# A change to a kernel

A Trainium2 kernel in raw Bass. Each change is traced through the code before it is run; then its result is given, and at the end why.

## The inputs

From the reference program:

~~~python
D_MODEL = 2048
BATCH = 1
SEQ = 512
DEPTH = 1
CHUNK = 64
HEAD_DIM = 64
EPS = 1e-5
A_Q_HEADS = 16
A_KV_HEADS = 4
A_GROUP = A_Q_HEADS // A_KV_HEADS
A_WINDOW = 128
A_PREV_CHUNKS = A_WINDOW // CHUNK - 1
A_WIDTH = A_Q_HEADS * HEAD_DIM
A_KV_WIDTH = A_KV_HEADS * HEAD_DIM
B_HEADS = 16
B_PREV_CHUNKS = 8
B_REL_CLIP = 256
B_WIDTH = B_HEADS * HEAD_DIM
IN_WIDTH = A_WIDTH + 2 * A_KV_WIDTH + 3 * B_WIDTH
D_FF = 4 * D_MODEL
NEG_INF = -1e30
kernel_name = "gated_chunk_hybrid_swa_relbias_encoder"
_drawn_inputs = setup_inputs
def setup_inputs(seed: int = 0) -> dict:
    key = jax.random.key(seed)
    ks = jax.random.split(key, 16)
    f32 = jnp.float32
    def w(k, shape, fan_in):
        return jax.random.normal(k, shape, f32) * (fan_in ** -0.5)
    return {
        "x": jax.random.normal(ks[0], (BATCH, SEQ, D_MODEL), f32),
        "norm_mix_g": 1.0 + 0.05 * jax.random.normal(ks[1], (DEPTH, D_MODEL), f32),
        "w_in": w(ks[2], (DEPTH, D_MODEL, IN_WIDTH), D_MODEL),
        "a_sinks": 0.5 * jax.random.normal(ks[3], (DEPTH, A_KV_HEADS, A_GROUP), f32),
        "b_rel_bias": 0.1 * jax.random.normal(ks[4], (DEPTH, B_HEADS, 2 * B_REL_CLIP + 1), f32),
        "w_branch_a": w(ks[5], (DEPTH, A_WIDTH, D_MODEL), A_WIDTH),
        "w_branch_b": w(ks[6], (DEPTH, B_WIDTH, D_MODEL), B_WIDTH),
        "w_gate": w(ks[7], (DEPTH, D_MODEL, 2 * D_MODEL), D_MODEL),
        "w_out": w(ks[8], (DEPTH, D_MODEL, D_MODEL), D_MODEL),
        "norm_mlp_g": 1.0 + 0.05 * jax.random.normal(ks[9], (DEPTH, D_MODEL), f32),
        "w_mlp_in": w(ks[10], (DEPTH, D_MODEL, D_FF), D_MODEL),
        "w_mlp_out": w(ks[11], (DEPTH, D_FF, D_MODEL), D_FF),
        "norm_final_g": 1.0 + 0.05 * jax.random.normal(ks[12], (D_MODEL,), f32),
    }
def setup_inputs(seed=0):
    import zlib
    import numpy as np
    out = dict(_drawn_inputs(seed))
    spreads = {}
    factors = {'norm_mix_g': 4.055, 'a_sinks': 52.776, 'b_rel_bias': 8.0, 'norm_mlp_g': 2.921}
    for name, (base, spread) in spreads.items():
        noise = np.random.default_rng([zlib.crc32(name.encode()), seed]).standard_normal(out[name].shape)
        drawn = base * np.exp(spread * noise) if base else spread * noise
        out[name] = __import__('jax').numpy.asarray(drawn.astype(out[name].dtype))
    for name, factor in factors.items():
        out[name] = (out[name] * factor).astype(out[name].dtype)
    return out
~~~

## The kernel

This version passes the check below. Parts that the changes do not touch are left out, as marked.

~~~python
from contextlib import ExitStack
import numpy as np
import concourse.bass as bass
from concourse import mybir
F32 = mybir.dt.float32
F32R = mybir.dt.float32r
ALU = mybir.AluOpType
ACT = mybir.ActivationFunctionType
AX = mybir.AxisListType
P = 128
D = 2048
SEQ = 512
CHUNK = 64
DH = 64
A_HEADS, A_KV, B_HEADS = 16, 4, 16
HEADS = A_HEADS + B_HEADS
# ... lines 17 to 23 left out
TT = SEQ // P
CB = 256
KU = 4
QC = 512
# ... lines 28 to 41 left out
OUT_BLOCKS = (0, 4, 1, 5, 2, 6, 3, 7)
# ... lines 43 to 45 left out
BLOCK_OF, SUM_OF = {0: 0, 3: 3, 5: 2}, {1: 0, 4: 1, 2: 2, 6: 3}
# ... lines 47 to 51 left out
BLOCKS = ([("k", "a", 0), ("q", "a", 0), ("v", "a", 0), ("q", "a", 1), ("k", "b", 0), ("q", "a", 2),
           ("v", "b", 0), ("q", "a", 3), ("g", "a", 0), ("g", "b", 0), ("q", "b", 0)]
          + [(kind, "b", g) for g in (1, 2, 3) for kind in "qkv"]
          + [("g", "a", 1), ("g", "b", 1)])
COL0 = {("q", "a"): 0, ("k", "a"): A_WIDTH, ("v", "a"): A_WIDTH + A_KVW,
# ... lines 57 to 66 stand in the diff
    return sum(kind != "g" for kind, _, _ in BLOCKS[:c + 1])
def slot_of(mixer, g):
    return 1 if mixer == "a" else g % 2
def up_place(s, v):
    return UP_ORDER.index((s, v))
# ... lines 72 to 75 left out
def form_places():
    now, spare, places = list(range(FORMS)), list(range(FORMS, FORM_SLOTS)), []
    for _ in range(CHUNKS):
# ... lines 79 to 81 left out
def form_count(c, f):
    return FORMS * c + (FORM_ORDER.index(f) if c else f) + 1
def head_tiles(h):
    if h < A_HEADS:
        places = ((4, 0), (4, P), (5, 0), (5, 2 * P))
        return [(max(0, t * P - CHUNK), P + CHUNK * (t > 0), *places[t], 2 * P * t - (P - CHUNK) * (t > 0))
                for t in range(TT)]
    out, at = [], 0
    for t in range(TT):
        n = (t + 1) * P
        out.append((0, n, *((4, 0), (4, P), (5, 0), (6, 0))[t], at))
        at += n
# ... lines 94 to 108 stand in the diff
    x_tiles = x[0].rearrange("(t p) d -> p t d", p=P)
    x_blocks = x_features.rearrange("(k p) s -> p k s", p=P)
    out_tiles = out[0].rearrange("(t p) d -> p t d", p=P)
    def rows(w):
        return w[0].rearrange("(k p) n -> p k n", p=P)
    win, wga, wba, wbb = rows(w_in), rows(w_gate), rows(w_branch_a), rows(w_branch_b)
    wout = rows(w_out)
    with ExitStack() as ctx:
        def sb(name, shape, dt=F32, into=ctx):
            return into.enter_context(nc.sbuf_tensor(name, shape, dt))
        def sem(name):
            return ctx.enter_context(nc.semaphore(name))
        bank = ctx.enter_context(nc.psum_tensor("bank", [P, 8, 512], F32))
        spare_features = ExitStack()
        sb("spare_pad", [P, 14 * SEQ], F32, spare_features)
        q_twice = sb("q_twice", [P, 2, SEQ], F32R, spare_features)
        spare_features.close()
        stream = sb("stream", [P, TT * D])
        identity = sb("identity", [P, P])
# ... lines 128 to 131 left out
        rms_row = sb("rms_row", [P, SEQ])
        mixers = ExitStack()
# ... lines 134 to 136 left out
        xn_hi = sb("xn_hi", [P, KB, SEQ], F32R, mixers)
        xn_lo = sb("xn_lo", [P, KB, SEQ], F32R, mixers)
        side = sb("side", [P, 4096], F32, mixers)
# ... lines 140 to 152 stand in the diff
        sinks = sb("sinks", [P, A_HEADS], F32, first_phase)
        neg_max = sb("neg_max", [P, TT], F32, first_phase)
        row_max = sb("row_max", [P, TT], F32, first_phase)
        row_sum = sb("row_sum", [P, TT], F32, first_phase)
        sink_exp = sb("sink_exp", [P, TT], F32, first_phase)
        row_inv = sb("row_inv", [P, TT], F32, first_phase)
        first_phase.close()
        at_hi = sb("at_hi", [P, KB, SEQ], F32R, mixers)
        at_lo = sb("at_lo", [P, KB, SEQ], F32R, mixers)
        mixers.close()
        up_phase = ExitStack()
# ... lines 164 to 166 left out
        unused_squares = sb("unused_squares", [P, QC], F32, up_phase)
# ... lines 168 to 242 left out
        def q_parts(h):
            return (q_hi[:, 0, :], q_lo[:, 0, :]) if h >= HEADS - 4 else (q_twice[:, 0, :], q_twice[:, 1, :])
        def q_place(h):
            if h < A_HEADS:
# ... lines 247 to 259 stand in the diff
                r = slice((i % 2) * DH, (i % 2 + 1) * DH)
                return scaled[r], q_hi[r], q_lo[r]
            if kind == "q":
                s = slice(2 * (i % 2), 2 * (i % 2) + 2)
# ... lines 264 to 270 left out
        const_landed = sem("const_landed")
# ... lines 272 to 280 left out
        squared = sem("squared")
# ... lines 282 to 303 left out
        scores_done = sem("scores_done")
        biased = sem("biased")
        max_ready = sem("max_ready")
        exp_done = sem("exp_done")
# ... lines 308 to 314 stand in the diff
        att_lo = sem("att_lo")
        att_ready = sem("att_ready")
        at_hi_done = sem("at_hi_done")
# ... lines 318 to 381 left out
        block = ctx.enter_context(nc.Block())
        @block.sync
        def _(sp):
            def load(b, u, src, width):
# ... lines 386 to 388 left out
                dst = landing[:, s, :].rearrange("p (k n) -> p k n", n=width)
                sp.dma_start(dst, src).then_inc(unit_landed[s], 16)
# ... lines 391 to 393 left out
            def strip(h):
                if h >= 2:
                    sp.wait_ge(biased, TT * (h - 1))
# ... lines 397 to 403 left out
            def load_x(k0, k1, landed):
                sp.dma_start(feat[:, k0:k1, :], x_blocks[:, k0:k1, :]).then_inc(landed, 16)
# ... lines 406 to 410 left out
            for c, (kind, mixer, i) in enumerate(BLOCKS):
                if kind == "g":
                    w, col = wga, (0 if mixer == "a" else D) + i * CB
                else:
                    w, col = win, COL0[kind, mixer] + i * CB
                for u in range(KU):
# ... lines 417 to 425 left out
                    if c == 1:
                        for t in ((0,), (1, 2), (3,), ())[u]:
                            sp.dma_start(x_rows[:, t, :], x_tiles[:, t, :]).then_inc(rows_landed[t], 16)
# ... lines 429 to 431 left out
                    if c == 1 and u == 0:
                        sp.dma_start(identity[:], identity_in).then_inc(const_landed, 16)
                        sp.dma_start(sinks[:], a_sinks.rearrange("o k g -> o (k g)").partition_broadcast(P))\
                            .then_inc(sinks_landed, 16)
                    if c == 1 and u == 3:
                        sp.wait_ge(rel_extended, 1)
                        sp.dma_start(rel_rows, rel_table).then_inc(rel_stored, 16)
                        strip(0)
# ... lines 440 to 446 stand in the diff
                for u in range(2):
                    load(b, 2 + u, wbb[:, KU * u:KU * (u + 1), bass.ds(nb * CB, CB)], CB)
            with sp.Fori(0, LOOP2) as i:
# ... lines 450 to 456 left out
            def store_turned(n):
                c = OUT_BLOCKS[n]
                sp.wait_ge(block_turned, n + 1)
                for f in range(4):
                    part = slice(32 * f, 32 * (f + 1))
                    cols = slice(c * CB + 64 * f, c * CB + 64 * (f + 1))
# ... lines 463 to 505 left out
            def load_raw(i):
                m, j, h = i // PIECES, i % PIECES // 2, i % 2
                src = down_blocks[m // 2, m % 2, BLOCK_OF[j]] if j in BLOCK_OF else down_totals[m // 2, m % 2, SUM_OF[j]]
                sp.dma_start(down_raw[i % RAW_SLOTS], src[:, 2 * h:2 * h + 2, :]).then_inc(down_landed[i % RAW_SLOTS], 16)
            def load_hidden(c, b, dst):
                sp.dma_start(dst, hidden_rows[c, b]).then_inc(blocks_landed[b], 16)
# ... lines 512 to 547 left out
            for t in range(TT):
                for scaled_half, half in ((act_scaled, t // 2), (dve_scaled, 1 - t // 2)):
                    sp.wait_ge(scaled_half, t + 1)
                    cols = slice(half * D // 2, (half + 1) * D // 2)
                    sp.dma_start(out_tiles[:, t, cols], x_tok[:, t, cols]).then_inc(stored, 16)
            sp.wait_ge(stored, 16 * 2 * TT)
        @block.scalar
        def _(act):
            def split(b, u):
# ... lines 557 to 559 left out
                nc.scalar.activation(w_hi[:, u % SPLIT, :], landing[:, u % LAND, :], ACT.Copy).then_inc(unit_hi, 1)
# ... lines 561 to 572 left out
            def rms_to_all():
                act.wait_ge(row_made, 1)
                nc.scalar.activation(rms_row[:], bank[:, SPREAD_BANK, :], ACT.Copy).then_inc(row_ready, 1)
            def evacuate(c):
                kind, mixer, i = BLOCKS[c]
# ... lines 578 to 586 left out
                elif mixer == "b" and i:
                    if kind == "k":
                        act.wait_ge(scores_done, A_HEADS + 4 * (i - 1))
                    else:
                        act.wait_ge(pv_done, A_HEADS + 4 * (i - 1))
                if kind == "k":
                    nc.scalar.activation(k_half((mixer, i), 0, 0), scaled[0:DH, 0:2, :], ACT.Copy)
                    nc.scalar.activation(k_half((mixer, i), 0, 1), scaled[DH:P, 0:2, :], ACT.Copy).then_inc(proj_hi, 1)
                    return
                src, hi, _ = block_parts(c)
                nc.scalar.activation(hi, src, ACT.Copy).then_inc(proj_hi, 1)
            def double_q(h):
                mixer, g = ("a", h // 4) if h < A_HEADS else ("b", (h - A_HEADS) // 4)
# ... lines 600 to 603 left out
                for twice, part in zip(q_parts(h), (q_hi, q_lo)):
                    for half in range(2):
                        ins = nc.scalar.activation(twice[half * DH:(half + 1) * DH], part[r:r + DH, qb, :].bitcast(F32), ACT.Copy)
                ins.then_inc(q_doubled, 1)
            def exponentials(h):
                act.wait_ge(max_ready, h + 1)
                if h < A_HEADS:
                    nc.scalar.activation(sink_exp[:], neg_max[:], ACT.Exp, bias=sinks[:, h:h + 1])
                for t, (_, n, _, _, at) in enumerate(head_tiles(h)):
# ... lines 613 to 626 stand in the diff
                if h >= 2:
                    act.wait_ge(att_ready, h - 1)
                nc.scalar.activation(from_v_lo[o:o + DH, :], bank[DH:P, PV_BANK, :], ACT.Copy)\
                    .then_inc(att_lo, 1)
            def stage(n):
                if n in PV_AT:
                    attended(PV_AT.index(n))
# ... lines 634 to 640 stand in the diff
                    double_q(SCORES_AT.index(n + 1))
            act.dma_start(gains[:], norm_gains).then_inc(gains_landed, 16)
            act.wait_ge(ones_ready, 1)
            nc.scalar.activation(row_sum[:], ones[:, 0:TT], ACT.Copy)
            act.wait_ge(gains_landed, 16)
            for i in range(KB):
                norm_block(i)
                if i == 0:
                    act.wait_ge(start_landed, 16)
                    nc.scalar.activation(w_hi[:, 0, 0:CB], landing[:, 0, 0:CB], ACT.Copy).then_inc(start_hi, 1)
                if i == 1:
                    act.wait_ge(unit_landed[0], 16)
                    nc.scalar.activation(w_hi[:, 0, CB:], landing[:, 0, CB:], ACT.Copy).then_inc(unit_hi, 1)
                if i in (3, 7, 11):
                    split(0, i // 4 + 1)
            for t in range(TT):
                if t != 2:
# ... lines 658 to 666 stand in the diff
            rms_to_all()
            act.wait_ge(sinks_landed, 16)
            for n in range(2 * KU, UNITS1):
# ... lines 670 to 675 left out
            act.wait_ge(scores_done, HEADS)
            def outputs_hi(groups):
                for g in groups:
                    if g == KB // 2 - 1:
                        act.wait_ge(att_ready, HEADS)
                    nc.scalar.activation(at_hi[:, 2 * g:2 * g + 2, :], feat[:, 2 * g:2 * g + 2, :], ACT.Copy)\
# ... lines 682 to 722 left out
            def form_high(kp):
# ... lines 724 to 727 left out
                nc.scalar.activation(form_hi[kp], form_raw[kp][:, 0:FORMS, :], ACT.Copy).then_inc(form_hi_done, 1)
# ... lines 729 to 735 left out
            def up_high(n):
# ... lines 737 to 746 left out
                nc.scalar.activation(up_hi[n % 2], up_raw[n % 3][:, 1:8, :], ACT.Copy).then_inc(up_hi_done, 1)
# ... lines 748 to 753 left out
            def sum_squares(k):
                act.wait_ge(h_back, 16 * TT)
                if k:
                    act.wait_ge(squared, SQUARED_X + k)
                t, q = k % TT, k // TT
                nc.scalar.activation(unused_squares[:], x_tok[:, t, q * QC:(q + 1) * QC], ACT.Square,
                                     accum_out=squares[:, t, q:q + 1]).then_inc(squared, 1)
# ... lines 761 to 825 left out
            def final_scale(t0, group, left):
# ... lines 827 to 829 left out
                for t in (t0, t0 + 1):
                    part = x_tok[:, t, 0:D // 2] if left else x_tok[:, t, D // 2:D]
                    nc.scalar.activation(part, part, ACT.Copy, scale=stat[:, 5, t:t + 1]).then_inc(act_scaled, 1)
# ... lines 833 to 839 left out
        def _(dve):
            steps = [0]
            def step(ins):
                steps[0] += 1
                ins.then_inc(stat_step, 1)
                dve.wait_ge(stat_step, steps[0])
            def split(b, u):
                dve.wait_ge(unit_hi, 4 * b + (u + 1))
                s = u % SPLIT
                nc.vector.tensor_tensor(w_lo[:, s, :], landing[:, u % LAND, :], w_hi[:, s, :].bitcast(F32),
                                        ALU.subtract).then_inc(unit_lo, 1)
            def inverse_rms(t0, t1, squares_count, roots_count):
                dve.wait_ge(squared, squares_count)
# ... lines 853 to 868 left out
            def norm_block(i):
                dve.wait_ge(norm_hi, i + 1)
                nc.vector.scalar_tensor_tensor(out=xn_lo[:, i, :], in0=feat[:, i, :],
                                               scalar=gains[:, 0, i:i + 1], in1=xn_hi[:, i, :].bitcast(F32),
                                               op0=ALU.mult, op1=ALU.subtract).then_inc(norm_lo, 1)
            def by_token(blocks):
                return rms_row[:].unsqueeze(1).broadcast_to([P, blocks, SEQ])
            def scale_block(c):
                kind, mixer, i = BLOCKS[c]
# ... lines 878 to 884 left out
                if kind == "g":
                    ins = nc.vector.tensor_tensor(gate[:, i, "ab".index(mixer)], pair, by_token(2), ALU.mult)
                elif kind == "k":
                    ins = nc.vector.tensor_tensor(scaled[:, 0:2, :], pair, by_token(2), ALU.mult)
                elif kind == "v":
                    ins = nc.vector.tensor_tensor(
# ... lines 891 to 893 left out
                elif mixer == "b":
                    ins = nc.vector.scalar_tensor_tensor(out=scaled[:, 0:2, :], in0=pair, scalar=DH ** -0.5,
                                                         in1=by_token(2), op0=ALU.mult, op1=ALU.mult)
                else:
                    r = (i % 2) * DH
                    for hh in range(4):
                        src = bank[(hh % 2) * DH:(hh % 2 + 1) * DH, 2 * (c % 2) + hh // 2, :]
                        ins = nc.vector.scalar_tensor_tensor(
                            out=scaled[r:r + DH, hh, :], in0=src, scalar=DH ** -0.5,
                            in1=rms_row[r:r + DH, :], op0=ALU.mult, op1=ALU.mult)
                ins.then_inc(scaled_ready, 1)
            def block_lo(c):
# ... lines 906 to 908 left out
                kind, mixer, i = BLOCKS[c]
                if kind == "k":
                    for half in range(2):
                        r = half * DH
                        ins = nc.vector.tensor_tensor(k_half((mixer, i), 1, half), scaled[r:r + DH, 0:2, :],
                                                      k_half((mixer, i), 0, half).bitcast(F32), ALU.subtract)
                    ins.then_inc(proj_ready, 1)
                    return
                src, hi, lo = block_parts(c)
                nc.vector.tensor_tensor(lo, src, hi.bitcast(F32), ALU.subtract).then_inc(proj_ready, 1)
            def biased_scores(h):
                s = h % 2
                dve.wait_ge(strip_landed[s], 16 * (h // 2 + 1))
                if h >= A_HEADS:
                    nc.vector.memset(strips[0:CHUNK, s, 0:CHUNK], MASKED).then_inc(strip_masked, 1)
# ... lines 924 to 930 stand in the diff
                    nc.vector.tensor_tensor_reduce(
                        out=probs[:, at:at + n], in0=bank[:, bk, col:col + n], in1=reverse, scale=1.0,
                        scalar=LOWEST, op0=ALU.add, op1=ALU.max, accum_out=row_max[:, t:t + 1]).then_inc(biased, 1)
                dve.wait_ge(biased, TT * (h + 1))
                if h < A_HEADS:
# ... lines 936 to 939 left out
            def attended(h):
                dve.wait_ge(att_lo, h + 1)
                o = (h % 2) * DH
                nc.vector.tensor_tensor(feat[o:o + DH, h // 2, :], bank[0:DH, PV_BANK, :],
                                        from_v_lo[o:o + DH, :], ALU.add).then_inc(att_ready, 1)
            sum_steps = [0]
            def normalise(h):
                dve.wait_ge(exp_done, TT * (h + 1))
                if h < A_HEADS:
# ... lines 949 to 951 left out
                sum_steps[0] += 1
                nc.vector.reciprocal(row_inv[:], row_max[:] if h < A_HEADS else row_sum[:]).then_inc(sum_step, 1)
                dve.wait_ge(sum_step, sum_steps[0])
# ... lines 955 to 969 stand in the diff
                if i == 0:
                    dve.wait_ge(x_start_landed, 16)
                elif i == 1:
# ... lines 973 to 976 left out
                if i == 0:
                    dve.wait_ge(start_hi, 1)
                    nc.vector.tensor_tensor(w_lo[:, 0, 0:CB], landing[:, 0, 0:CB], w_hi[:, 0, 0:CB].bitcast(F32),
                                            ALU.subtract).then_inc(start_lo, 1)
                if i == 1:
                    dve.wait_ge(unit_hi, 1)
                    nc.vector.tensor_tensor(w_lo[:, 0, CB:], landing[:, 0, CB:], w_hi[:, 0, CB:].bitcast(F32),
                                            ALU.subtract).then_inc(unit_lo, 1)
# ... lines 985 to 1003 left out
            unseen = probs[:, P:P + (TT - 1) * 2 * P].rearrange("p (t n) -> p t n", n=2 * P)
            nc.vector.memset(unseen[:, :, 0:CHUNK], 0.0).then_inc(unseen_zero, 1)
            dve.wait_ge(sinks_landed, 16)
            dve.wait_ge(const_landed, 16)
# ... lines 1008 to 1010 left out
            for n in range(2 * KU, UNITS1 + 1):
                m = n - 2
                head = SCORES_AT.index(m) if m in SCORES_AT else None
                if head is not None:
                    biased_scores(head)
                split(n // 4, n % 4)
# ... lines 1017 to 1027 stand in the diff
                    block_lo(m // KU - 1)
            for g in range(KB // 2):
                if g == 0:
                    dve.wait_ge(pv_done, HEADS - 4)
                if g == 2:
                    split(B2, 1)
                    dve.wait_ge(pv_done, HEADS)
                if g == 4:
                    attended(HEADS - 1)
                    scale_block(N_BLOCKS1 - 1)
                dve.wait_ge(at_hi_done, g + 1)
                nc.vector.tensor_tensor(at_lo[:, 2 * g:2 * g + 2, :], feat[:, 2 * g:2 * g + 2, :],
                                        at_hi[:, 2 * g:2 * g + 2, :].bitcast(F32), ALU.subtract)\
# ... lines 1041 to 1101 left out
            def residual(n):
# ... lines 1103 to 1106 left out
                nc.vector.tensor_tensor(h, h, bank[:, out_pair(n):out_pair(n) + 2, :], ALU.add).then_inc(block_added, 1)
# ... lines 1108 to 1115 left out
            def turn_block(n):
                dve.wait_ge(block_added, n + 1)
                for k in range(2):
                    out = turned_block[n].rearrange("p (t k i) -> p t k i", k=2, i=32)[:, :, k, :]
                    ins = nc.vector.transpose(out, feat[:, 2 * OUT_BLOCKS[n] + k, :])
                ins.then_inc(block_turned, 1)
# ... lines 1122 to 1257 left out
            def add_product(m, j):
# ... lines 1259 to 1269 left out
                for t in range(2):
# ... lines 1271 to 1273 left out
                    elif j == 0:
                        ins = nc.vector.tensor_tensor(first_sum[:, n, t, :], first_sum[:, n, t, :], src, ALU.add)
                    else:
                        row, half, minus = ADDED[j]
                        dst = x_tok[:, 2 * row + t, half * D // 2 + n * QC:half * D // 2 + (n + 1) * QC]
                        ins = nc.vector.scalar_tensor_tensor(
# ... lines 1280 to 1282 left out
            def add_first_sum(m):
                n = m % 2
                dve.wait_ge(evacuated, PIECES * m + 2)
                for row, half, minus in ((0, 1, 1), (1, 0, 0), (1, 1, 1)):
                    for t in range(2):
                        dst = x_tok[:, 2 * row + t, half * D // 2 + n * QC:half * D // 2 + (n + 1) * QC]
# ... lines 1289 to 1349 left out
        def _(pool):
            def add(out, a, b):
                return nc.gpsimd.tensor_tensor(out, a, b, ALU.add)
            def subtract(out, a, b):
                return nc.gpsimd.tensor_tensor(out, a, b, ALU.subtract)
            def form_sums():
                for block_count, part, done in ((8, form_raw_a[:], 0), (12, form_raw_b[:, 0:2], 4)):
                    pool.wait_ge(block_raw, block_count)
                    subtract(part[:, :, 1, :], part[:, :, 7, :], part[:, :, 6, :]).then_inc(form_summed, 1)
                    subtract(part[:, :, 4, :], part[:, :, 0, :], part[:, :, 7, :]).then_inc(form_summed, 1)
                    pool.wait_ge(form_summed, done + 1)
                    subtract(part[:, :, 2, :], part[:, :, 1, :], part[:, :, 0, :]).then_inc(form_summed, 1)
# ... lines 1362 to 1365 left out
                subtract(part[:, :, 4, :], part[:, :, 0, :], part[:, :, 7, :]).then_inc(form_summed, 1)
            def totals(m, part):
                if m < 2:
                    blocks, sums = up_ends[m], up_totals[m]
                else:
                    step = m - 2
                    blocks, sums = down_blocks[step // 2, step % 2], down_totals[step // 2, step % 2]
                def copied(src, dst):
                    pool.dma_start(dst, src).then_inc(totals_copied, 16)
                def added(src, dst):
                    pool.dma_start(dst, src, accum_op=ALU.add, max_dma_last_dim=8192).then_inc(totals_added, 16)
# ... lines 1377 to 1379 left out
                elif part == 1:
                    pool.wait_ge(totals_copied, 16 * (4 * m + 2))
                    added(blocks[1], sums[0])
                    added(blocks[2], sums[1])
# ... lines 1384 to 1386 left out
                elif part == 3:
                    pool.wait_ge(totals_copied, 16 * (4 * m + 3))
                    added(blocks[2], sums[2])
                elif part == 4:
                    pool.wait_ge(totals_added, 16 * (4 * m + 3))
                    copied(sums[2], sums[3])
                else:
# ... lines 1394 to 1399 stand in the diff
            form_sums()
            def block_sum(c, f):
                k = places[c]
                if f == 1:
                    pool.wait_ge(blocks_landed[2], 16 * c + 16)
                    pool.wait_ge(blocks_landed[3], 16 * c + 16)
                    ins = subtract(raw_form[k[1]], token_block[:], raw_form[k[6]])
                elif f == 2:
                    pool.wait_ge(blocks_landed[0], 16 * c + 16)
                    pool.wait_ge(block_summed, 4 * c + 1)
                    ins = subtract(raw_form[k[2]], raw_form[k[1]], raw_form[k[0]])
                elif f == 4:
                    ins = subtract(raw_form[k[4]], raw_form[k[0]], token_block[:])
                else:
                    pool.wait_ge(blocks_landed[1], 16 * c + 16)
                    pool.wait_ge(block_summed, 4 * c + 2)
                    ins = add(raw_form[k[5]], raw_form[k[3]], raw_form[k[2]])
                ins.then_inc(block_summed, 1)
# ... lines 1418 to 1425 left out
        def _(pe):
# ... lines 1427 to 1435 left out
            def first_block():
                for u in range(KU):
# ... lines 1438 to 1444 left out
                    for k in range(KU):
# ... lines 1446 to 1449 left out
                        for nb in range(2):
                            cols = slice(nb * P, (nb + 1) * P)
                            ins = product(bank[:, nb, :], wh[:, k, cols], wl[:, k, cols], xn_hi[:, i, :],
                                          xn_lo[:, i, :], i == 0, i == KB - 1)
                    ins.then_inc(unit_used, 1)
            def features(b, u, pair, k0, first, last, x_hi, x_lo):
# ... lines 1456 to 1459 left out
                for nb in range(2):
                    for k in range(KU):
                        cols = slice(nb * P, (nb + 1) * P)
                        ins = product(bank[:, pair + nb, :], wh[:, k, cols], wl[:, k, cols],
                                      x_hi[:, k0 + k, :], x_lo[:, k0 + k, :],
                                      first and k == 0, last and k == KU - 1)
                ins.then_inc(unit_used, 1)
            def values(b, u, pair):
# ... lines 1468 to 1471 left out
                for k in range(KU):
                    for t in range(TT):
                        cols = slice(t * P, (t + 1) * P)
                        kb = KU * u + k
                        dst = bank[:, pair + t // 2, (t % 2) * CB:(t % 2 + 1) * CB]
                        ins = product(dst, xn_hi[:, kb, cols], xn_lo[:, kb, cols], wh[:, k, :], wl[:, k, :],
                                      kb == 0 and t % 2 == 0, kb == KB - 1, skip_group_check=True)
                ins.then_inc(unit_used, 1)
            def scores(h):
# ... lines 1481 to 1487 stand in the diff
                kb = g // 2 if mixer == "a" else hh // 2
                keys = k_parts[:, slot_of(mixer, g), kb, r // DH, :]
                pe.wait_ge(q_doubled, h + 1)
                for k, query in enumerate(q_parts(h)):
                    for t, (first, n, bk, col, _) in enumerate(head_tiles(h)):
                        ins = nc.tensor.matmul(bank[:, bk, col:col + n], query[:, t * P:(t + 1) * P],
# ... lines 1494 to 1527 stand in the diff
                ins.then_inc(pv_done, 1)
            pe.wait_ge(ones_ready, 1)
            for _ in range(WARM_UP):
                nc.tensor.matmul(bank[:, SPREAD_BANK, 0:P], ones, ones, start=True, stop=True)
            first_block()
            for n in range(KU, UNITS1):
                c, u = n // KU, n % KU
                kind, _, _ = BLOCKS[c]
                if u == 0 and c >= 2:
                    pe.wait_ge(scaled_ready, c - 1)
                if kind == "v":
# ... lines 1539 to 1541 left out
                if n == KU + 2:
                    spread_rms()
                if n in PV_AT:
# ... lines 1545 to 1552 stand in the diff
                    pe.wait_ge(at_lo_done, 2 * u + 2)
                    features(b, u, 0, KU * u, u == 0, u == 1, at_hi, at_lo)
                pe.wait_ge(scaled_ready, 2 * nb + N_BLOCKS1)
# ... lines 1556 to 1576 left out
            for n in range(8):
                if n == 0:
                    pe.wait_ge(att_ready, HEADS)
# ... lines 1580 to 1587 left out
            def up(n, s, v):
# ... lines 1589 to 1593 left out
                for j in range(FORMS):
                    for kk in range(2):
# ... lines 1596 to 1598 left out
                        cols = slice(kk * P, (kk + 1) * P)
                        ins = product(up_products(s, j, j + 1)[:, 0, :], up_hi[n % 2][:, j, cols],
# ... lines 1601 to 1603 left out
                ins.then_inc(up_used, 1)
# ... lines 1605 to 1619 left out
            for i in range(PIECES * STEPS):
# ... lines 1621 to 1627 left out
                for kk in range(2):
                    kb = 2 * h + kk
                    cols = slice(kk * QC, (kk + 1) * QC)
                    for t in range(2):
                        tokens = slice(t * P, (t + 1) * P)
                        ins = product(bank[:, down_bank(m, j) + t, :], form[:, 1, kb, tokens], form[:, 0, kb, tokens],
                                      part[:, 0, cols], part[:, 1, cols], kb == 0 and j < 3, kb == 3,
                                      skip_group_check=True)
                ins.then_inc(piece_used, 1)
# ... lines 1637 to 1678 left out
~~~

## The check

Each version is built for the chip and then run in the instruction-level simulator with its race detector on. The run must end, and the outputs must be finite and agree with the reference within bounds. A version can fail by a data race, a semaphore race, a deadlock, NaN or inf, wrong values, a read of memory that it has not written, or a refusal by the build. The simulator fills memory that was never written with NaN and refuses most reads of bytes that still belong to an earlier tile. The race detector takes semaphore waits and drains, with what follows from them, as order. Queue order serves between TensorE's matmuls and transposes, except in the row-tile case below; on another engine it does not order a compute instruction's write after an earlier compute instruction's read, whatever the distance. It also counts as data races, when nothing orders them, two engines on one PSUM bank and 32-partition quadrant, reads included; two matmuls from different row tiles of one tiling mode into one bank and quadrant; and two Pool instructions in which different Q7 cores both read or both write the same 16 partitions, the cores being counted from each operand's start partition. A wait on an engine's compute instruction covers its earlier compute instructions. Most reads of SBUF or PSUM bytes last written under another tensor's name are refused, padding included.

## Change 1, to the kernel above

~~~diff
--- before.py
+++ after.py
@@ -57,10 +57,9 @@
         ("q", "b"): A_WIDTH + 2 * A_KVW, ("k", "b"): A_WIDTH + 2 * A_KVW + B_WIDTH,
         ("v", "b"): A_WIDTH + 2 * A_KVW + 2 * B_WIDTH}
 UNITS1 = KU * len(BLOCKS)
-SCORES_AT = [13 + 2 * k for k in range(16)] + [46, 48, 51, 53, 56, 59, 62, 65, 68, 71, 74, 76, 78, 81, 83, 85]
-TURN_AT = [n + 1 for n in SCORES_AT]
-PV_AT = [n + 2 for n in SCORES_AT]
-PV_AT[28] = 81
+SCORES_AT = [13 + 2 * k for k in range(16)] + [46, 48, 51, 53, 56, 59, 62, 65, 68, 71, 74, 76, 78, 80, 82, 84]
+TURN_AT = [n + 3 for n in SCORES_AT[:-1]] + [SCORES_AT[-1] + 2]
+PV_AT = [n + 4 for n in SCORES_AT[:-1]] + [SCORES_AT[-1] + 3]
 def block_no(kind, mixer, index):
     return BLOCKS.index((kind, mixer, index))
 def ready_count(c):
@@ -94,15 +93,17 @@
     return out
 def turned_keys(h, t):
     return P * (1 + (t > 0)) if h < A_HEADS else P * (t + 1)
-def bank_end(h, t):
-    tiles = head_tiles(h)
-    return max(i for i in range(TT) if tiles[i][2] == tiles[t][2]) + 1
+def turned_blocks(h):
+    if h < A_HEADS:
+        return [(t, j) for j in range(TT) for t in (j, j + 1) if t < TT]
+    return [(t, j) for j in range(TT) for t in range(j, TT)]
 PV_BANK = 7
 PROBS = sum(n for _, n, _, _, _ in head_tiles(HEADS - 1))
 def build(nc, x, w_in, a_sinks, b_rel_bias, w_branch_a, w_branch_b, w_gate, w_out,
           norm_final_g, x_features, norm_gains, identity_in, alibi_in, up_units, x_turned, up_ends, down_blocks, out):
     rel_rows = nc.dram_tensor("rel_rows", (B_HEADS, REL_ROW), F32, kind="Internal").ap()
     h_rows = nc.dram_tensor("h_rows", (SEQ, D), F32, kind="Internal").ap()
+    turned_probs = nc.dram_tensor("turned_probs", (2, P, PROBS), F32, kind="Internal").ap()
     hidden_rows = nc.dram_tensor("hidden_rows", (CHUNKS, 4, P, 4, CB), F32, kind="Internal").ap()
     up_totals = nc.dram_tensor("up_totals", (2, 4, P, UP_END, CB), F32, kind="Internal").ap()
     down_totals = nc.dram_tensor("down_totals", (CHUNKS, 2, 4, P, 4, QC), F32, kind="Internal").ap()
@@ -140,13 +141,18 @@
         prologue = ExitStack()
         x_rows = sb("x_rows", [P, TT, D], F32, prologue)
         prologue.close()
+        raw_probs = ExitStack()
+        sb("raw_probs_pad", [P, PROBS], F32, raw_probs)
+        pt_raw = sb("pt_raw", [P, PROBS], F32, raw_probs)
+        raw_probs.close()
         first_phase = ExitStack()
+        pt_hi = sb("pt_hi", [P, PROBS], F32R, first_phase)
+        pt_lo = sb("pt_lo", [P, PROBS], F32R, first_phase)
         q_hi = sb("q_hi", [P, 4, SEQ], F32R, first_phase)
         q_lo = sb("q_lo", [P, 4, SEQ], F32R, first_phase)
         k_parts = sb("k_parts", [P, 2, 2, 2, SEQ], F32R, first_phase)
         v_parts = sb("v_parts", [P, 2, TT, 4, 2 * DH], F32R, first_phase)
-        pt_hi = sb("pt_hi", [P, TT, 512], F32R, first_phase)
-        pt_lo = sb("pt_lo", [P, TT, 512], F32R, first_phase)
+        probs_by_block = sb("probs_by_block", [P, PROBS], F32, first_phase)
         probs = sb("probs", [P, PROBS], F32, first_phase)
         strips = sb("strips", [P, 2, STRIP], F32, first_phase)
         from_v_lo = sb("from_v_lo", [P, SEQ], F32, first_phase)
@@ -247,13 +253,27 @@
                 return h // 4 % 2 * DH, h % 4
             g, hh = (h - A_HEADS) // 4, h % 4
             return hh % 2 * DH, 2 * (g % 2) + hh // 2
-        def turned_part(part, h, t):
-            if h >= A_HEADS:
-                return part[:, t, 0:P * (t + 1)]
-            if t == 0:
-                return part[:, 0:1, 0:P]
-            at = 512 * (t - 1) + P
-            return part[:].rearrange("p t n -> p (t n)")[:, at:at + 768].rearrange("p (b n) -> p b n", n=384)[:, :, 0:P]
+        def turned_size(h):
+            return 4 * 32 * len(turned_blocks(h))
+        def keys_first(part, h):
+            return part[:, 0:turned_size(h)].rearrange("p (a b j) -> p a b j", a=4, j=32)
+        def store_probs(queue, h, out):
+            queue.wait_ge(probs_turned, h + 1)
+            if h >= 2:
+                queue.wait_ge(turned_back, 64 * (h - 1))
+            size = turned_size(h)
+            queue.dma_start(turned_probs[h % 2, :, 0:size], probs_by_block[:, 0:size]).then_inc(out, 16)
+        def load_probs(queue, h, out, landed, back):
+            queue.wait_ge(out, landed)
+            if h:
+                queue.wait_ge(pv_done, h)
+            size = turned_size(h)
+            for r in range(4):
+                rows = slice(32 * r, 32 * (r + 1))
+                cols = slice(r * size // 4, (r + 1) * size // 4)
+                src = turned_probs[h % 2, :, cols].rearrange("(a c) n -> c a n", c=32)
+                queue.dma_start(pt_raw[rows, 0:size].rearrange("p (a n) -> p a n", a=4), src)\
+                    .then_inc(back, 16)
         def block_parts(c):
             kind, mixer, i = BLOCKS[c]
             if kind == "q" and mixer == "a":
@@ -308,7 +328,11 @@
         sum_step = sem("sum_step")
         probs_ready = sem("probs_ready")
         unseen_zero = sem("unseen_zero")
-        pt_done = sem("pt_done")
+        probs_turned = sem("probs_turned")
+        turned_out = sem("turned_out")
+        turned_back = sem("turned_back")
+        last_out = sem("last_out")
+        last_back = sem("last_back")
         pt_hi_done = sem("pt_hi_done")
         pt_lo_done = sem("pt_lo_done")
         pv_done = sem("pv_done")
@@ -440,7 +464,14 @@
                         strip(1)
                     if n - 6 in SCORES_AT and SCORES_AT.index(n - 6) + 2 < HEADS:
                         strip(SCORES_AT.index(n - 6) + 2)
+                    if n - 6 in SCORES_AT:
+                        store_probs(sp, SCORES_AT.index(n - 6), turned_out)
+                    if n - 7 in SCORES_AT:
+                        h = SCORES_AT.index(n - 7)
+                        load_probs(sp, h, turned_out, 16 * (h + 1), turned_back)
                     n += 1
+            store_probs(sp, HEADS - 2, turned_out)
+            load_probs(sp, HEADS - 2, turned_out, 16 * (HEADS - 1), turned_back)
             def load_branches(b, nb):
                 for u in range(2):
                     load(b, u, wba[:, KU * u:KU * (u + 1), bass.ds(nb * CB, CB)], CB)
@@ -613,14 +644,13 @@
                     nc.scalar.activation(probs[:, at:at + n], probs[:, at:at + n], ACT.Exp,
                                          bias=neg_max[:, t:t + 1], accum_out=row_sum[:, t:t + 1])\
                         .then_inc(exp_done, 1)
-            def turned_probs(h):
-                for t, (first, n, bk, col, _) in enumerate(head_tiles(h)):
-                    act.wait_ge(pt_done, TT * h + bank_end(h, t))
-                    turned = bank[:, bk, col:col + turned_keys(h, t)]
-                    if h < A_HEADS:
-                        turned = turned.rearrange("p (b n) -> p b n", n=P)
-                    nc.scalar.activation(turned_part(pt_hi, h, t), turned, ACT.Copy)\
-                        .then_inc(pt_hi_done, 1)
+            def turned_high(h):
+                if h < HEADS - 1:
+                    act.wait_ge(turned_back, 64 * (h + 1))
+                else:
+                    act.wait_ge(last_back, 64)
+                size = turned_size(h)
+                nc.scalar.activation(pt_hi[:, 0:size], pt_raw[:, 0:size], ACT.Copy).then_inc(pt_hi_done, 1)
             def attended(h):
                 act.wait_ge(pv_done, h + 1)
                 o = (h % 2) * DH
@@ -634,7 +664,7 @@
                 if n in SCORES_AT:
                     exponentials(SCORES_AT.index(n))
                 if n in TURN_AT:
-                    turned_probs(TURN_AT.index(n))
+                    turned_high(TURN_AT.index(n))
                 if n % KU == 0:
                     evacuate(n // KU - 1)
                 if n + 1 in SCORES_AT:
@@ -658,9 +688,9 @@
                     split(1, (0, 1, None, 2)[t])
                 act.wait_ge(rows_landed[t], 16)
                 for g in (0, 1):
-                    if t >= 2:
-                        act.wait_ge(squared, 2 * t + g - 3)
-                    nc.scalar.activation(pt_hi[:, (2 * t + g) % 4, :], x_rows[:, t, g * QC:(g + 1) * QC], ACT.Square,
+                    if t >= 1:
+                        act.wait_ge(squared, 2 * t + g - 1)
+                    nc.scalar.activation(pt_hi[:, g * QC:(g + 1) * QC], x_rows[:, t, g * QC:(g + 1) * QC], ACT.Square,
                                          accum_out=squares[:, t, g:g + 1]).then_inc(squared, 1)
             roots(0, TT, 1)
             split(1, 3)
@@ -924,7 +954,7 @@
                     dve.wait_ge(strip_masked, h - A_HEADS + 1)
                 dve.wait_ge(scores_done, h + 1)
                 if h:
-                    dve.wait_ge(pt_done, TT * h)
+                    dve.wait_ge(probs_turned, h)
                 for t, (_, n, bk, col, at) in enumerate(head_tiles(h)):
                     part = strips[:, s, 0:n]
                     reverse = bass.AP(part.tensor, part.offset + n - 1, [part.ap[0], [-1, n]])
@@ -955,15 +985,24 @@
                 for t, (_, n, _, _, at) in enumerate(head_tiles(h)):
                     nc.vector.tensor_scalar(probs[:, at:at + n], probs[:, at:at + n], row_inv[:, t:t + 1], None,
                                             ALU.mult).then_inc(probs_ready, 1)
-            def turned_probs(h):
-                for t, (first, n, bk, col, _) in enumerate(head_tiles(h)):
-                    dve.wait_ge(pt_hi_done, TT * h + bank_end(h, t))
-                    turned = bank[:, bk, col:col + turned_keys(h, t)]
-                    if h < A_HEADS:
-                        turned = turned.rearrange("p (b n) -> p b n", n=P)
-                    nc.vector.tensor_tensor(turned_part(pt_lo, h, t), turned, turned_part(pt_hi, h, t).bitcast(F32),
-                                            ALU.subtract)\
-                        .then_inc(pt_lo_done, 1)
+            def turn_probs(h):
+                dve.wait_ge(probs_ready, TT * (h + 1))
+                if h == 0:
+                    dve.wait_ge(unseen_zero, 1)
+                else:
+                    dve.wait_ge(turned_out, 16 * h)
+                blocks = turned_blocks(h)
+                out = probs_by_block[:, 0:turned_size(h)].rearrange("p (r b j) -> p b r j", r=4, j=32)
+                for k, (t, j) in enumerate(blocks):
+                    _, n, _, _, at = head_tiles(h)[t]
+                    start = at + n - turned_keys(h, t) + P * (j if h >= A_HEADS else j - max(t - 1, 0))
+                    ins = nc.vector.transpose(out[:, k], probs[:, start:start + P])
+                ins.then_inc(probs_turned, 1)
+            def turned_low(h):
+                dve.wait_ge(pt_hi_done, h + 1)
+                size = turned_size(h)
+                nc.vector.tensor_tensor(pt_lo[:, 0:size], pt_raw[:, 0:size], pt_hi[:, 0:size].bitcast(F32),
+                                        ALU.subtract).then_inc(pt_lo_done, 1)
             nc.vector.memset(ones, 1.0).then_inc(ones_ready, 1)
             dve.wait_ge(gains_landed, 16)
             for i in range(KB):
@@ -1017,11 +1056,12 @@
                 if n == 2 * KU:
                     block_lo(0)
                 if m in TURN_AT:
-                    turned_probs(TURN_AT.index(m))
+                    turned_low(TURN_AT.index(m))
                 if m in PV_AT:
                     attended(PV_AT.index(m))
                 if head is not None:
                     normalise(head)
+                    turn_probs(head)
                 if m % KU == KU - 1:
                     scale_block(m // KU)
                 if m % KU == 0:
@@ -1394,6 +1434,9 @@
                     pool.wait_ge(totals_copied, 16 * (4 * m + 4))
                     added(blocks[3], sums[3])
             for m in range(2 + STEPS):
+                if m == 9:
+                    store_probs(pool, HEADS - 1, last_out)
+                    load_probs(pool, HEADS - 1, last_out, 16, last_back)
                 pool.wait_ge(unit_used, 12 + 8 * m if m < 10 else 84 + 10 * (m - 9))
                 for part in range(6):
                     totals(m, part)
@@ -1481,7 +1524,7 @@
                 mixer, g = ("a", h // 4) if h < A_HEADS else ("b", (h - A_HEADS) // 4)
                 hh = h % 4
                 if h:
-                    pe.wait_ge(pt_lo_done, TT * h)
+                    pe.wait_ge(biased, TT * h)
                 pe.wait_ge(proj_ready, max(ready_count(block_no(kind, mixer, g if kind == "q" or mixer == "b" else 0))
                                            for kind in "qk"))
                 r, _ = q_place(h)
@@ -1494,34 +1537,21 @@
                                                keys[:, first:first + n], start=col == 0 and k == 0, stop=k == 1,
                                                skip_group_check=True)
                 ins.then_inc(scores_done, 1)
-            def turn_probs(h):
-                if h == 0:
-                    pe.wait_ge(const_landed, 16)
-                    pe.wait_ge(unseen_zero, 1)
-                for t, (_, n, bk, col, at) in enumerate(head_tiles(h)):
-                    pe.wait_ge(probs_ready, TT * h + t + 1)
-                    keys = turned_keys(h, t)
-                    start = at + n - keys
-                    for k in range(keys // P):
-                        ins = nc.tensor.transpose(bank[:, bk, col + k * P:col + (k + 1) * P],
-                                                  probs[:, start + k * P:start + (k + 1) * P], identity[:])
-                    ins.then_inc(pt_done, 1)
             def times_v(h):
                 mixer, g = ("a", 0) if h < A_HEADS else ("b", (h - A_HEADS) // 4)
                 head = h // 4 if h < A_HEADS else h % 4
                 s = slot_of(mixer, g)
                 pe.wait_ge(proj_ready, ready_count(block_no("v", mixer, g)))
-                pe.wait_ge(pt_lo_done, TT * (h + 1))
+                pe.wait_ge(pt_lo_done, h + 1)
                 if h:
                     pe.wait_ge(att_ready, h)
+                blocks = turned_blocks(h)
                 for j in range(TT):
-                    if h < A_HEADS:
-                        n = P + CHUNK * (j < TT - 1)
-                        dst = bank[:, PV_BANK, j * P:j * P + n]
-                    else:
-                        dst = bank[:, PV_BANK, j * P:].rearrange("p (t q) -> p t q", q=P)
+                    at = [k for k, block in enumerate(blocks) if block[1] == j]
+                    k0, k1 = at[0], at[-1] + 1
+                    dst = bank[:, PV_BANK, j * P:(j + k1 - k0) * P].rearrange("p (t a q) -> p t a q", a=4, q=32)
                     for part in (pt_hi, pt_lo):
-                        moving = part[:, j, 0:n] if h < A_HEADS else part[:, j:TT, j * P:(j + 1) * P]
+                        moving = keys_first(part, h)[:, :, k0:k1, :].rearrange("p a t q -> p t a q")
                         ins = nc.tensor.matmul(dst, v_parts[:, s, j, head, :], moving,
                                                start=j == 0 and part is pt_hi,
                                                stop=j == TT - 1 and part is pt_lo, skip_group_check=True)
@@ -1545,8 +1575,6 @@
                     times_v(PV_AT.index(n))
                 if n in SCORES_AT:
                     scores(SCORES_AT.index(n))
-                if n in TURN_AT:
-                    turn_probs(TURN_AT.index(n))
             def branches(b, nb):
                 pe.wait_ge(scaled_ready, 2 * nb + (N_BLOCKS1 - 1))
                 for u in range(2):
~~~

### Trace

1. The diff, hunk by hunk.
- SCORES_AT: the last two entries become 82 and 84. TURN_AT is scores+3 (last +2), PV_AT is scores+4 (last +3).
- `turned_blocks` replaces `bank_end`. New DRAM tensor `turned_probs` (2 slots).
- SBUF: `raw_probs_pad` and `pt_raw` under `raw_probs`, closed. `first_phase` then starts with flat `pt_hi` and `pt_lo`. `probs_by_block` is new.
- Helpers `keys_first`, `store_probs` and `load_probs` replace `turned_part`. Semaphores: probs_turned, turned_out/back, last_out/back replace pt_done.
- SP gains a store and a load per head. Pool does head 31 at m==9.
- ACT: `turned_high`; the squares dump into `pt_hi[:, g*QC:...]`.
- DVE: `turn_probs` (32x32 transposes), `turned_low`, a probs_turned wait.
- PE: transposes removed, scores wait on `biased`, `times_v` takes new operands.

2. Layout arithmetic. PROBS = 128+256+384+512 = 1280 floats = 5120 bytes. Offsets from the `first_phase` base: pt_hi 0–5120, pt_lo 5120–10240, q_hi to 18432, q_lo to 26624, k_parts to 43008, v_parts to 59392, probs_by_block to 64512, probs to 69632. The old order was q_hi, q_lo, k_parts (32768 in all), v_parts, pt_hi, pt_lo (65536), probs to 70656. The phase shrinks by 1024 bytes, so space is no issue.

3. Is pt_raw on pt_lo's bytes a fault? The pad equals pt_hi's size, so they coincide exactly. The DMA writes as pt_raw, ACT and DVE read pt_raw, DVE writes pt_lo element for element in place, and PE reads pt_lo. The next load has `queue.wait_ge(pv_done, h)`, after PE's last read. Names match at every read.

4. x_rows overlaps pt_hi: its row t=0 covers bytes 0–8192. At t=0, g=0 the square reads floats 0–512 and writes the same bytes in place; g=1 does the same for 512–1024. Later t write 0–1024 again, bytes ACT has consumed; `2*t+g-1` covers slot g's previous write (t=1,g=0: 1; t=3,g=1: 6). The x_rows loads for t≥1 start at byte 8192. No clash on the printed lines.

5. Index check of the turn. Transposing 32x32 blocks puts P[query 32a+q, key 32r+c] at probs_by_block[32a+c, r, k, q]. `"(a c) n -> c a n"` for column group r lands it at pt_raw[32r+c, a, k, q]: keys on partitions. `keys_first` then gives (a, k, q), and `p t a q` matches dst. For an A head there are 7 blocks, 896 floats; start for t=1, j=0 is 192+192-256 = 128, where `unseen` holds zeros. B heads have 10 blocks, 1280 floats.
   A heads now also multiply queries 64–127 of tile j+1 by keys of tile j. The row sum covers those same 192 columns, so its exponentials must already be masked out.

6. Accumulation in bank 7: for A, j=0 starts columns 0–256; j=1 writes 128–384, adding on 128–256 and overwriting 256–384. The Trainium skill's PSUM page says a matmul without `first_mm` adds where the bit is set and overwrites where it is clear. B starts all 512 columns. Correct.

7. Semaphores and DRAM slots. Store h≥2 waits turned_back 64*(h-1): loads 0..h-2, so slot h%2 is free. DVE turn h waits turned_out 16h, freeing probs_by_block; for h=31 that is 496, and SP makes 31 stores. Head 30 is after the SP loop (82+6 = 88). Each load's four DMAs are waited for at the full 64*(h+1), and the next load is behind pv_done. Pool's head 31 has its own semaphores. Neither counts wrongly.

8. Could SP block the ring? For scores at S, SP stores after unit S+6, and DVE turns in iteration S+2, needing only earlier units. The load after S+7 needs PV of h-1, at PE unit at most S+2 with spacing 2. For the tail: head 30 turns at 85, PV 86; head 31 TURN 86, PV 87. Head 31's load waits pv_done 31, given at n=86, and ACT's `stage` calls attended before turned_high. Pool reaches m==9 after unit_used 76. No cycle is visible, the landing depth being left out.

9. PSUM banks 4–6: removing PE's pt_lo_done wait leaves `pe.wait_ge(biased, TT * h)`, and biased is the last reader of the scores. The waits const_landed and unseen_zero go from PE; unseen_zero reappears in DVE's turn. That closes the bank question.

10. What does the next phase lay over the moved tensors? `first_phase.close()` is followed by at_hi (0–32768) and at_lo (32768–65536). Formerly at_hi covered q_hi, q_lo and k_parts only, all finished when scores are. pt_hi and pt_lo were under at_lo groups 4–7, which DVE writes after `if g == 2: ... dve.wait_ge(pv_done, HEADS)`. Now at_hi group 0 (bytes 0–4096) is on pt_hi, group 1 (4096–8192) on pt_hi and pt_lo, group 2 on pt_lo too.

11. What orders at_hi group 0 after PE's `times_v(31)`? Printed before it: `act.wait_ge(scores_done, HEADS)`, with a further wait only for `g == KB // 2 - 1` (att_ready). scores_done 32 comes at PE unit 84; times_v(31), reading pt_hi and pt_lo, is at unit 87. ACT's own turned_high(31) orders nothing after PE's read. DVE's turned_low(31) reads pt_hi as well.

12. Could ACT's attended(31), which waits pv_done 32, come first? Its place is in lines left out. The printed DVE lines speak against it: at g==0 DVE waits only pv_done HEADS-4, besides at_hi_done 1, and HEADS not until g==2; attended(31) comes at g==4. Those staged waits have purpose only if group 0 runs before the last PV. `outputs_hi(groups)` taking a list suggests calls in pieces. The hunks add no pv_done wait there.

13. at_lo: groups 0–1 now cover k_parts, finished with scores; groups 2 on reach v_parts after pv_done HEADS; groups 6–7 reach probs_by_block and probs, consumed by then. These close.

14. Weighing. The arithmetic, counts and DRAM ring hold. The one open place is ACT writing at_hi groups 0–2 over pt_hi and pt_lo while PE may still read them for head 31 under the old scores-only wait. It would be reported as an unordered write after read; a stale-name read or wrong values would come only behind it. The remaining doubt is where ACT's final attended stands. The forecast is a data race.

Verdict before the run: it fails with a data race (chance of passing: 30 in 100).

### Result

The version failed with a data race.

~~~text
RaceCondition: Single-core race (core 0)
WRITE(at_hi) without proper synchronization with prior op WRITE(pt_hi) which is Activation instruction #479, but this WRITE is only synchronized with Activation instructions through #476.
Prior Instruction I-2679 : ACT Activation wait:S[last_back]>=64 out=[dt.float32r@pt_hi_set:[[1280, 128], [1, 1280]]] in=[dt.float32@pt_raw_set:[[1280, 128], [1, 1280]], 0, 1, 0] func=ActivationFunctionType.Copy  update:S[pt_hi_done]++1
Current Instruction I-2681 : ACT Activation wait:S[scores_done]>=32 out=[dt.float32r@at_hi_set:[[8192, 128], [1, 1024]]] in=[dt.float32@stream_set:[[8192, 128], [1, 1024]], 0, 1, 0] func=ActivationFunctionType.Copy  update:S[at_hi_done]++1
~~~

## Trying a fix

Steps 10 and 11 found this place: I-2681 is at_hi group 0, waiting only scores_done 32; I-2679, Activation #479, is turned_high(31). Order reaches #476 only. Restoring the old order puts pt_hi and pt_lo under at_lo groups guarded by pv_done HEADS; pt_raw must follow.

~~~diff
--- before.py
+++ after.py
@@ -143,14 +143,14 @@
         prologue.close()
         raw_probs = ExitStack()
-        sb("raw_probs_pad", [P, PROBS], F32, raw_probs)
+        sb("raw_probs_pad", [P, 24 * SEQ + PROBS], F32, raw_probs)
         pt_raw = sb("pt_raw", [P, PROBS], F32, raw_probs)
         raw_probs.close()
         first_phase = ExitStack()
-        pt_hi = sb("pt_hi", [P, PROBS], F32R, first_phase)
-        pt_lo = sb("pt_lo", [P, PROBS], F32R, first_phase)
         q_hi = sb("q_hi", [P, 4, SEQ], F32R, first_phase)
         q_lo = sb("q_lo", [P, 4, SEQ], F32R, first_phase)
         k_parts = sb("k_parts", [P, 2, 2, 2, SEQ], F32R, first_phase)
         v_parts = sb("v_parts", [P, 2, TT, 4, 2 * DH], F32R, first_phase)
+        pt_hi = sb("pt_hi", [P, PROBS], F32R, first_phase)
+        pt_lo = sb("pt_lo", [P, PROBS], F32R, first_phase)
         probs_by_block = sb("probs_by_block", [P, PROBS], F32, first_phase)
         probs = sb("probs", [P, PROBS], F32, first_phase)
~~~

at_hi again covers only q_hi, q_lo and k_parts, finished at scores_done 32. v_parts slot 0 meets at_lo groups 0 and 1, after pv_done 28; pt_hi and pt_lo, bytes 49152 to 59392, meet groups 4 to 6, after pv_done 32. The pad, 12288 + PROBS floats, keeps pt_raw exactly on pt_lo. The phase total is unchanged. The remaining risk is the 1024-byte shift of probs and later tensors under left-out overlays, or a later hidden fault. Chance of passing: 77 in 100.

The patched version passed the check.

The run confirms that the restored placement removes the reported pair and that the check finds no second fault behind it, although the patched version was not run on a chip. The patch cures the fault for the check. It gives up only the place of `pt_hi` and `pt_lo` at the head of the phase; stores, loads and DVE transposes stay. The forecast's 1024-byte shift brought no failure, and the printed code shows no other place to mend.

## Why change 1 failed

The deciding rule is the check's: on an engine other than TensorE, a queue position alone does not order a compute instruction's write after an earlier compute instruction's access to the same bytes, and here it was not taken as order between two writes by ScalarE. `scores(31)` needs `biased`, `q_doubled` and the projections, none of which follows the last `turned_high`. Before change 1, `at_hi` lay over `q_hi`, `q_lo` and `k_parts` only, whose last uses a scores wait does cover.

On a chip. This kernel was not run on a chip.

The trace in hindsight. The forecast of a data race was right, and steps 10 and 11 decided it. The pair was misnamed: step 14 is false in "reported as an unordered write after read", since the message reports a write after a write, both on Activation. Step 11 looked at `turned_high(31)` only for PE's read and passed over its own write of `pt_hi`.

Step 1 is incomplete: a third entry of `SCORES_AT` changed too, 81 to 80, but nothing rests on it. Step 12 argued from printed DVE lines, but the place of `attended(31)` on ScalarE is in lines left out. The result settles it: had `attended(31)` with `pv_done` 32 come first, #479 would have been covered through `pt_lo_done` and `pt_hi_done`. The reads by PE and by `turned_low(31)` were unordered too, though not reported: both come after `pt_hi_done` 32, so order after either would have covered #479; in the patched version `at_hi` no longer overlaps what they read.

To carry over, for the check. When a buffer moves within an overlaid SBUF region, recompute in bytes which later tensor now covers it. Check that the wait or drain before that tensor's first write to those bytes covers the buffer's last write as well as its last read, even when both writes are on one engine.
